# A change to a kernel

A Trainium2 kernel in Tile for eight cores. Each change is traced through the code before it is run; then its result is given, and at the end why.

## The inputs

From the reference program:

~~~python
D_MODEL = 1024
BATCH = 1
SEQ = 1024
DEPTH = 1
D_MIX = D_MODEL
HEAD_DIM = 64
D_ATTN = D_MIX // 2
N_Q_HEADS = D_ATTN // HEAD_DIM
N_KV_HEADS = 2
Q_PER_KV = N_Q_HEADS // N_KV_HEADS
WINDOW = 128
BLOCK = WINDOW
D_SSM = D_MIX - D_ATTN
SSM_GROUP = 16
N_SSM_GROUPS = D_SSM // SSM_GROUP
STATE = 64
D_KV = N_KV_HEADS * HEAD_DIM
D_IN = D_ATTN + 2 * D_KV + D_SSM
D_FF = ((8 * D_MODEL // 3 + 127) // 128) * 128
N_MOD = 9
EPS = 1e-6
kernel_name = "hybrid_swa_sinks_s5_macaron_sandwich_adaln"
~~~

The reference program's inputs, by name, type and shape, before any split over the cores:

~~~text
x: bfloat16 [1, 1024, 1024]
c: bfloat16 [1, 1024]
w_ada: bfloat16 [1, 1024, 9216]
b_ada: bfloat16 [1, 9216]
g_pre_ff1: bfloat16 [1, 1024]
g_post_ff1: bfloat16 [1, 1024]
w1_gate: bfloat16 [1, 1024, 2816]
w1_up: bfloat16 [1, 1024, 2816]
w1_down: bfloat16 [1, 2816, 1024]
g_pre_mix: bfloat16 [1, 1024]
g_post_mix: bfloat16 [1, 1024]
w_in: bfloat16 [1, 1024, 1280]
attn_sinks: bfloat16 [1, 8]
ssm_a_re: bfloat16 [1, 32, 64]
ssm_a_im: bfloat16 [1, 32, 64]
ssm_log_step: bfloat16 [1, 32]
ssm_b_re: bfloat16 [1, 32, 64, 16]
ssm_b_im: bfloat16 [1, 32, 64, 16]
ssm_c_re: bfloat16 [1, 32, 16, 64]
ssm_c_im: bfloat16 [1, 32, 16, 64]
ssm_d: bfloat16 [1, 512]
ssm_w_glu: bfloat16 [1, 512, 512]
ssm_b_glu: bfloat16 [1, 512]
g_attn_out: bfloat16 [1, 512]
g_ssm_out: bfloat16 [1, 512]
w_out: bfloat16 [1, 1024, 1024]
g_pre_ff2: bfloat16 [1, 1024]
g_post_ff2: bfloat16 [1, 1024]
w2_gate: bfloat16 [1, 1024, 2816]
w2_up: bfloat16 [1, 1024, 2816]
w2_down: bfloat16 [1, 2816, 1024]
~~~

## The kernel

This version passes the check below. Parts that the changes do not touch are left out, as marked.

~~~python
import numpy as np
import ml_dtypes
from concourse import bass, mybir
from concourse.libnrt import (
    PhysicalAddress,
    get_dma_mask_from_physical,
    logical_to_physical_core_id,
)
BF = mybir.dt.bfloat16
F32 = mybir.dt.float32
ACT = mybir.ActivationFunctionType
ALU = mybir.AluOpType
AX = mybir.AxisListType
ET = mybir.EngineType
EPS = 1e-6
# ... lines 16 to 42 left out
def _constants():
    bf = ml_dtypes.bfloat16
    ident = np.eye(128, dtype=np.float32)
# ... lines 46 to 49 left out
    selu = np.zeros((16, 8, 128), np.float32)
    for tj in range(8):
        for h in range(16):
            selu[h, tj, tj * 16 + h] = 1.0
    selu = selu.reshape(16, 1024).astype(bf)
# ... lines 55 to 58 left out
    bias = np.zeros((128, 8, 256), np.float32)
# ... lines 60 to 62 left out
    bias = bias.reshape(128, 2048).astype(bf)
# ... lines 64 to 71 left out
def _phys(rank_global, node):
    return logical_to_physical_core_id(rank_global, node & 1, trn_type="TRN2")
# ... lines 74 to 76 left out
def _kernel(tc, ins, outs):
    nc = tc.nc
    V, S, G, PE, SP = nc.vector, nc.scalar, nc.gpsimd, nc.tensor, nc.sync
# ... lines 80 to 85 left out
    def after(inst, dep):
        tc.add_manual_dep(
            inst.ins, dep.ins.name,
            mybir.DependencyInfo(mybir.DependencyClass.Sync, mybir.DependencyReason.DATA),
            reason="throttle",
        )
# ... lines 92 to 98 stand in the diff
        def psum():
            return pp.tile([128, 512], F32, tag="ps", name="ps")
        def flat(t):
            return t[:].rearrange("p a b -> p (a b)")
        adar1 = cp.tile([128, 128], BF, name="adar1")
        adar2 = cp.tile([128, 4, 128], BF, name="adar2")
        recv = cp.tile([128, 1024], BF, name="recv")
        kvp = cp.tile([128, 256], BF, name="kvp")
        rcv16 = cp.tile([48, 8, 512], BF, name="rcv16")
        urcv = rcv16[0:16]
        yrcv = rcv16[32:48]
        h3 = cp.tile([128, 2, 8, 128], BF, name="h3")
        x_own = cp.tile([128, 1024], BF, name="x_own")
# ... lines 112 to 114 left out
        S.dma_start(out=csb[:], in_=ins["c"].rearrange("o p -> p o"), allow_slow_non_contiguous=True)
        S.dma_start(out=w_ada[0][:, 0:2048], in_=ins["w_ada"][0][:, 0:2048])
        for arm in tc.SwitchCoreId([ET.SP], n=512):
# ... lines 118 to 121 left out
        cbf = cp.tile([128, 144], BF, name="cbf")
        S.dma_start(out=cbf[:], in_=d_small[:])
        ident = cbf[:, 0:128]
        sel16 = cbf[:, 128:144]
        g1r = cp.tile([8, 128], BF, name="g1r")
        S.dma_start(out=g1r[:], in_=ins["g_pre_ff1"][0].rearrange("(j c) -> j c", c=128))
        badar = cp.tile([16, 5, 128], BF, name="badar")
        V.memset(badar[:], 0.0)
        cc_cm = tc.collective(
            replica_groups=[list(range(8))],
            sems=8,
            shared_outs=[adar1[:], adar2[:], recv[:], kvp[:], rcv16[:], h3[:]],
        )
        with cc_cm as cc:
            (s_ada1, s_ada2, s_f1, s_kv, s_u, s_y, s_h3, s_f2) = cc.sems
            def p2p(dst_rank_of, o_ap, i_ap, sem, n_eng=16):
                for arm in tc.SwitchCoreId([ET.Pool], n=512):
                    lg = int(arm.logical)
                    base, me = lg - lg % 8, lg % 8
# ... lines 141 to 147 left out
                    cc.remote_dma(
                        o_ap, i_ap, remote_sem=sem,
# ... lines 150 to 172 left out
            def load_gu(pref, ci, dep=None):
                c0, n = CHUNKS[ci]
                tiles = []
                for nm in ("gate", "up"):
                    t = wp.tile([128, 8, n], BF, tag="w", name=f"w{nm}")
                    wdma(t[:], ins[f"{pref}_{nm}"][0, :, c0 : c0 + n].rearrange("(k p) n -> p k n", p=128), dep)
                    tiles.append(t)
                return tiles
            def load_dn(pref, ci, dep=None):
                f0, n = DCHUNKS[ci]
                t = wp.tile([128, 4, 1024], BF, tag="w", name="wdn")
                wdma(t[:, 0:n, :],
                     ins[f"{pref}_down"][0, f0 * 128 : (f0 + n) * 128, :].rearrange("(f p) n -> p f n", p=128), dep)
                return t
            w1gu = [load_gu("w1", 0)]
            eps_t = cp.tile([128, 1], F32, name="eps_t")
            V.memset(eps_t[:], EPS)
            cwin = cp.tile([128, 31], BF, name="cwin")
            V.memset(cwin[:], 0.0)
            adas2 = cp.tile([16, 4, 128], BF, name="adas2")
# ... lines 193 to 198 stand in the diff
                nst[0] += 1
                return st[:, nst[0] - 1 : nst[0]]
            cact = cp.tile([128, 2], F32, name="cact")
            S.activation(cact[:, 0:1], csb[:], ACT.Tanh, scale=0.5)
            V.tensor_scalar(cact[:, 1:2], cact[:, 0:1], 1.0, 0.5, ALU.add, ALU.mult)
            V.tensor_tensor(cwin[:, 15:16], cact[:, 1:2], csb[:], ALU.mult)
            def ada_group(ps_ap, g, n):
                for j in range(n):
                    col = (g * 16 + j) * 128
# ... lines 208 to 215 left out
            cc.remote_dma_broadcast_einops(adar1[:], adas1[:], remote_sem=s_ada1, repeat="R j c -> S (R j) c")
            cc.wait_inc(s_ada1, 16, acquire=[adar1[:]])
# ... lines 218 to 228 left out
            stu = wp.tile([128, 8, 512], BF, tag="w", name="stu")
# ... lines 230 to 232 left out
            wkg = wp.tile([128, 4096], BF, tag="w", name="wkg")
# ... lines 234 to 236 left out
            wdma(w_glu, ins["ssm_w_glu"][0].rearrange("(k p) n -> p k n", p=128))
            w_o = []
            for hf in range(2):
# ... lines 240 to 247 stand in the diff
                if nm != "g_pre_ff1":
                    G.dma_start(out=rows[r0 : r0 + n, :], in_=ins[nm][0].rearrange("(j c) -> j c", c=128))
                r0 += n
            for nm in ("ssm_a_re", "ssm_a_im"):
                G.dma_start(out=rows[r0 : r0 + 4, :].rearrange("g (t p) -> g t p", t=2),
                            in_=ins[nm][0].unsqueeze(1).to_broadcast([4, 2, 64]))
# ... lines 254 to 261 left out
            for hf, (na, nb) in enumerate((("ssm_b_re", "ssm_b_im"), ("ssm_b_im", "ssm_b_re"))):
                for k, nm in enumerate((na, nb)):
                    G.dma_start(out=bst[k * 64 : k * 64 + 64, hf],
                                in_=ins[nm][0].rearrange("g p h -> p g h"))
            cst = cp.tile([64, 2, 128], BF, name="cst")
            for hf, (na, nb) in enumerate((("ssm_c_re", "ssm_c_im"), ("ssm_c_im", "ssm_c_re"))):
# ... lines 268 to 278 stand in the diff
            G.dma_start(out=selu[:].rearrange("p a b -> p (a b)"), in_=d_selu[:])
            biast = cp.tile([128, 8, 256], BF, name="biast")
# ... lines 281 to 302 stand in the diff
            a1 = cp.tile([128, 8], F32, name="a1")
            sh1 = cp.tile([128, 8], F32, name="sh1")
            gv1 = cp.tile([128, 8], F32, name="gv1")
            ps = psum()
            PE.matmul(ps[:, 16:24], lhsT=g1r[:], rhs=cbf[0:8, 0:8], start=True, stop=True)
# ... lines 308 to 311 left out
            def modulate_T(xb, dg, dst_of_k, a_t, sh_t):
                for hf in range(2):
                    ps = psum()
                    for kk in range(4):
                        k = hf * 4 + kk
                        PE.matmul(ps[:, kk * 128 : kk * 128 + 128], lhsT=xb[:, k * 128 : k * 128 + 128],
                                  rhs=dg[:], start=True, stop=True)
# ... lines 319 to 325 stand in the diff
                            S.activation(dst_of_k(k), src, ACT.Identity,
                                         scale=a_t[:, k : k + 1], bias=sh_t[:, k : k + 1])
# ... lines 328 to 333 stand in the diff
                    ci, mi = MT_OF[m]
                    ps = psum()
                    for b in range(2):
                        for k in range(8):
                            PE.matmul(ps[:, b * 256 : b * 256 + 256],
                                      lhsT=wgu[ci][b][:, k, mi * 128 : mi * 128 + 128],
                                      rhs=hT[:, :, k, :], start=(k == 0), stop=(k == 7))
                    th = sb.tile([128, 256], F32, tag="th", name="th", bufs=2)
# ... lines 342 to 348 stand in the diff
            def ff_dn(act, wdn, tt, hf, stop=True):
                ps = psum()
                for f in range(11):
                    PE.matmul(ps[:], lhsT=act[:, f, tt * 128 : tt * 128 + 128],
                              rhs=wdn[f // 4][:, f % 4, hf * 512 : hf * 512 + 512],
                              start=(f == 0), stop=(stop and f == 10))
                return ps
            HS = [slice(0, 512), slice(512, 1024)]
            def ff_down(act, wdn, sem, gaB, fill=()):
                fill = list(fill) + [None] * 4
                snd = sb.tile([128, 1024], BF, tag="snd", name="snd")
                p0 = ff_dn(act, wdn, 0, 0)
                S.copy(snd[:, 0:512], p0[:])
                if fill[0]:
                    fill[0]()
                p1 = ff_dn(act, wdn, 0, 1)
                V.tensor_copy(snd[:, 512:1024], p1[:])
                p2p(lambda me: me ^ 1, recv[:], snd[:], sem)
# ... lines 367 to 402 stand in the diff
            def filler(m):
                def add(fn):
                    fillers.setdefault(m, []).append(fn)
                    return fn
                return add
            for _g in range(1, 5):
                @filler(_g + 1)
                def _(g=_g):
# ... lines 411 to 417 stand in the diff
                    adar2[:].rearrange("p g c -> p (g c)"), adas2[:].rearrange("p g c -> p (g c)"),
                    remote_sem=s_ada2, repeat="R j f -> S (R j) f")
                cc.wait_inc(s_ada2, 16, acquire=[adar2[:]])
# ... lines 421 to 431 stand in the diff
            def _():
                ps = psum()
                mc = [mod_cols(ps, 16 * g, adar2[:, g, :]) for g in range(4)]
                for nm, gsh, osh, gsc, osc, gv in (("2", 1, 8, 2, 0, GP2), ("3", 3, 0, 3, 8, GP3)):
                    sh = cp.tile([128, 8], F32, name="sh" + nm)
                    a = cp.tile([128, 8], F32, name="a" + nm)
                    V.tensor_copy(sh[:], mc[gsh - 1][:, osh : osh + 8])
# ... lines 439 to 446 stand in the diff
                    for kk in range(4):
                        j = o + hf * 4 + kk
# ... lines 449 to 458 stand in the diff
                return cp.tile(shape, dt, name=name)
            dt_, zr, fq, t4, f8, den, l1, CR, CI = (vt(n_, P4) for n_ in
# ... lines 461 to 463 left out
            mag, LR, LI, ph, pr_, phc = (vt(n_, T17) for n_ in ("mag", "LR", "LI", "ph", "pr_", "phc"))
            SINT, COST, RT = (vt(n_, [128, 4, 128]) for n_ in ("SINT", "COST", "RT"))
# ... lines 466 to 468 left out
            CLp = vt("CLp", [128, 4, 16, 16], BF)
            CLs = vt("CLs", [128, 4, 8, 16], BF)
            W1T = vt("W1T", [128, 2, 4, 8, 16], BF)
            sgn_m = vt("sgn_m", [128, 1])
            bgl = vt("bgl", P4)
            GC = vt("GC", [128, 4, 129], BF)
            GS = vt("GS", [128, 4, 129], BF)
# ... lines 476 to 482 left out
            def _():
                ps = psum()
                PE.matmul(ps[:, 0:64], lhsT=rows[:], rhs=cbf[0:64, 0:64], start=True, stop=True)
                V.tensor_copy(vecs[:], ps[:, 0:64])
                S.activation(dt_[:], lst[:], ACT.Exp)
                V.tensor_tensor(zr[:], vecs[:, ARE : ARE + 4], dt_[:], ALU.mult)
                V.tensor_tensor(fq[:], vecs[:, AIM : AIM + 4], dt_[:], ALU.mult)
                V.tensor_scalar(fq[:], fq[:], INV_2PI, None, ALU.mult)
                V.tensor_scalar(t4[:], fq[:], MAGIC, MAGIC, ALU.add, ALU.subtract)
                V.tensor_tensor(fq[:], fq[:], t4[:], ALU.subtract)
                V.tensor_scalar(f8[:], fq[:], 8.0, None, ALU.mult)
                V.tensor_scalar(t4[:], f8[:], MAGIC, MAGIC, ALU.add, ALU.subtract)
                V.tensor_tensor(f8[:], f8[:], t4[:], ALU.subtract)
            @filler(3)
            def _():
# ... lines 498 to 515 left out
            def _():
                V.tensor_tensor(LR[:], LR[:], mag[:], ALU.mult)
                V.tensor_tensor(LI[:], LI[:], mag[:], ALU.mult)
                V.tensor_scalar(SINT[:], SINT[:], sg, None, ALU.mult)
                V.tensor_copy(RT[:], mag[:, :, 8:9].to_broadcast([128, 4, 128]))
                V.memset(RT[:, :, 0:1], 0.0)
# ... lines 522 to 572 left out
            def cprods(g):
                cprod(CLp[:, g, 7:16, :], 0, 9, g, C1, C2, ALU.add)
                cprod(CLs[:, g], 1, 8, g, C2, C1, ALU.subtract)
                cprod(W1T[:, 0, g], 9, 8, g, BB1, BB2, ALU.add)
                cprod(W1T[:, 1, g], 9, 8, g, BB2, BB1, ALU.subtract)
            for _m in (7, 8):
                @filler(_m)
                def _(m=_m):
                    cprods(m - 7)
            def run_fillers(m):
                for fn in fillers.get(m, ()):
# ... lines 584 to 633 stand in the diff
            kvo = cp.tile([128, 256], BF, name="kvo")
            ps = psum()
            for k in range(8):
                PE.matmul(ps[:, 0:128], lhsT=w_kv[:, k, 0:128], rhs=h2[:, k, :], start=(k == 0), stop=(k == 7))
            for k in range(8):
                PE.matmul(ps[:, 128:256], lhsT=h2[:, k, :], rhs=w_kv[:, k, 128:256], start=(k == 0), stop=(k == 7))
            S.copy(kvo[:], ps[:, 0:256])
            p2p(lambda me: (me + 1) % 8, kvp[:], kvo[:], s_kv, n_eng=8)
            cc.wait_inc(s_kv, 8, acquire=[kvp[:]])
            qT = cp.tile([128, 4, 128], BF, name="qT")
            ps = psum()
            for i in range(4):
                for k in range(8):
                    wv = w_q[:, k, i].rearrange("p v d -> p (v d)")
# ... lines 648 to 667 stand in the diff
            V.tensor_tensor(xr[:], psx[:], flat(COST), ALU.mult)
            V.tensor_tensor(xs[:], pss[:], flat(SINT), ALU.mult)
# ... lines 670 to 727 stand in the diff
                        PE.matmul(ps[:, (e * 2 + jb_) * 128 : (e * 2 + jb_) * 128 + 128],
# ... lines 729 to 738 stand in the diff
                for jb_, kvt in ((0, kvp), (1, kvo)):
                    PE.matmul(ps[:, h * 64 : h * 64 + 64], lhsT=pT[:, h, jb_, :],
                              rhs=kvt[:, 128 + kv * 64 : 192 + kv * 64], start=(jb_ == 0), stop=(jb_ == 1))
            at = cp.tile([128, 8, 64], BF, name="at")
            V.tensor_tensor(at[:], ps[:].rearrange("p (h d) -> p h d", h=8),
# ... lines 744 to 752 stand in the diff
                PE.matmul(ps[:, k * 128 : k * 128 + 128], lhsT=atf[:, k * 128 : k * 128 + 128], rhs=dga[:],
                          start=True, stop=True)
# ... lines 755 to 770 stand in the diff
                    PE.matmul(psg[:, o * 128 : o * 128 + 128], lhsT=w_glu[:, k, o * 128 : o * 128 + 128],
                              rhs=yT[:, k, :], start=(k == 0), stop=(k == 3))
            psm = [psum(), psum()]
            for hf in range(2):
                for k in range(4):
                    PE.matmul(psm[hf][:], lhsT=aT[:, k, :], rhs=w_o[0][:, k, HS[hf]],
                              start=(k == 0), stop=(k == 3))
            mixa = sb.tile([128, 1024], F32, tag="f", name="mixa", bufs=2)
            thg = xs[:].rearrange("p (a b) -> p a b", a=4)
# ... lines 780 to 786 stand in the diff
            V.tensor_tensor(sq[:], sT[:], sT[:], ALU.mult)
            S.copy(mixa[:, 0:512], psm[0][:])
            V.tensor_copy(mixa[:, 512:1024], psm[1][:])
            ps = psum()
            for k in range(4):
                PE.matmul(ps[:, 0:1], lhsT=sq[:, k, :], rhs=onesb[:], start=(k == 0), stop=(k == 3))
            psm = [psum(), psum()]
            for hf in range(2):
                for k in range(4):
# ... lines 796 to 840 stand in the diff
~~~

## The check

Each version is built for the chip and then run in the instruction-level simulator with its race detector on. The run must end, and the outputs must be finite and agree with the reference within bounds. A version can fail by a data race, a semaphore race, a deadlock, NaN or inf, wrong values, a read of memory that it has not written, or a refusal by the build. The simulator fills memory that was never written with NaN and refuses most reads of bytes that still belong to an earlier tile. Tile gives a tile its slot at its first write; tiles of one tag take their slots in the order in which the code first writes them, while other ready work may be reordered; a deadlock over slots is found when the kernel is built.

## Change 1, to the kernel above

~~~diff
--- before.py
+++ after.py
@@ -92,7 +92,7 @@
         return inst
     with (
         tc.tile_pool(name="const", bufs=1) as cp,
-        tc.tile_pool(name="wts", bufs=11) as wp,
+        tc.tile_pool(name="wts", bufs=9) as wp,
         tc.tile_pool(name="work", bufs=1) as sb,
         tc.tile_pool(name="psum", bufs=8, space=bass.MemoryType.PSUM) as pp,
     ):
@@ -193,6 +193,8 @@
             V.memset(adas2[:], 0.0)
             rows = cp.tile([64, 128], BF, name="rows")
             V.memset(rows[:], 0.0)
+            gp16 = cp.tile([16, 3, 128], BF, name="gp16")
+            V.memset(gp16[:], 1.0)
             st = cp.tile([128, 40], F32, name="st")
             nst = [0]
             def stat():
@@ -240,8 +242,9 @@
                 t = wp.tile([128, 4, 1024], BF, tag="w", name="w_o")
                 wdma(t[:], ins["w_out"][0, hf * 512 : hf * 512 + 512, :].rearrange("(k p) n -> p k n", p=128))
                 w_o.append(t)
-            w_u = wp.tile([128, 8, 4, 8, 16], BF, tag="w", name="w_u")
-            w_q = wp.tile([128, 8, 4, 2, 64], BF, tag="w", name="w_q")
+            w_u = wp.tile([128, 8, 4, 8, 16], BF, tag="wu", name="w_u", bufs=1)
+            w_q = wp.tile([128, 8, 4, 2, 64], BF, tag="wq", name="w_q", bufs=1)
+            w2gu = [load_gu("w2", i) for i in range(3)]
             r0 = 0
             for nm, n in (("g_pre_ff1", 8), ("g_pre_mix", 8), ("g_pre_ff2", 8),
                           ("g_attn_out", 4), ("g_ssm_out", 4), ("ssm_b_glu", 4)):
@@ -268,11 +271,9 @@
                 for k, nm in enumerate((na, nb)):
                     G.dma_start(out=cst[:, hf, k * 64 : k * 64 + 64],
                                 in_=ins[nm][0].rearrange("g h p -> (g h) p"))
-            gpost = {}
-            gpt = wp.tile([128, 4, 1024], BF, tag="w", name="gpt")
             for gi, nm in enumerate(("g_post_ff1", "g_post_mix", "g_post_ff2")):
-                gpost[nm] = gpt[:, gi]
-                G.dma_start(out=gpost[nm], in_=ins[nm][:].to_broadcast([128, 1024]))
+                o = (0, 8, 0)[gi]
+                G.dma_start(out=gp16[o : o + 8, gi, :], in_=ins[nm][0].rearrange("(j c) -> j c", c=128))
             sinkb = cp.tile([128, 8], BF, name="sinkb")
             G.dma_start(out=sinkb[:], in_=ins["attn_sinks"][:].to_broadcast([128, 8]))
             selu = cp.tile([16, 8, 128], BF, name="selu")
@@ -281,22 +282,36 @@
             G.dma_start(out=biast[:].rearrange("p a b -> p (a b)"), in_=d_bias[:])
             junk = sb.tile([128, 1024], BF, tag="junk", name="junk")
             rw = cp.tile([128, 4], F32, name="rw")
-            def rstd_of(src, dst, scale=1.0, mul=1.0):
-                S.activation(rw[:, 0:1], src, ACT.Ln, scale=scale, bias=eps_t[:])
-                S.activation(dst, rw[:, 0:1], ACT.Exp, scale=-0.5)
+            I32 = mybir.dt.int32
+            ri = cp.tile([128, 4], I32, name="ri")
+            def newton(y, v, t, dst, c):
+                V.tensor_scalar(t, y, y, v, ALU.mult, ALU.mult)
+                V.scalar_tensor_tensor(dst, t, -c, y, ALU.add, ALU.mult)
+            def rstd_bits(src, dst, col=0, scale=1.0):
+                v, y, t = vn[:, 3 * col : 3 * col + 1], vn[:, 3 * col + 1 : 3 * col + 2], vn[:, 3 * col + 2 : 3 * col + 3]
+                V.tensor_scalar(v, src, scale, EPS, ALU.mult, ALU.add)
+                V.tensor_scalar(ri[:, col : col + 1], v.bitcast(I32), 1, None, ALU.logical_shift_right)
+                V.tensor_scalar(y.bitcast(I32), ri[:, col : col + 1], -1.0, 1597463007.0, ALU.mult, ALU.add)
+                newton(y, v, t, y, 3.0)
+                newton(y, v, t, dst, 12.0)
+            vn = cp.tile([128, 12], F32, name="vn")
+            def rstd_act(v, dst):
+                S.activation(rw[:, 2:3], v, ACT.Abs_reciprocal_sqrt)
+                newton(rw[:, 2:3], v, rw[:, 3:4], dst, 3.0)
             def warm(func):
                 S.activation(rw[:, 1:2], eps_t[:], func)
-            def diag_of(r_ap):
+            def diag_of(r_ap, f):
                 dg = sb.tile([128, 128], BF, tag="diag", name="diag", bufs=2)
-                V.tensor_scalar(dg[:], ident, r_ap, None, ALU.mult)
+                V.tensor_scalar(dg[:], ident, r_ap, f, ALU.mult, ALU.mult)
                 return dg
             dgs = []
+            sx = []
             for i, xt in enumerate((x_own, x_par)):
                 a, b = stat(), stat()
                 S.activation(junk[:], xt[:], ACT.Square, scale=1.0 / 32.0, accum_out=a)
-                rstd_of(a, b)
-                dgs.append(diag_of(b))
-            warm(ACT.Tanh)
+                rstd_bits(a, b, i)
+                dgs.append(diag_of(b, 0.0625))
+                sx.append(a)
             def mod_cols(ps, col, src):
                 PE.matmul(ps[:, col : col + 16], lhsT=src, rhs=sel16, start=True, stop=True)
                 return ps[:, col : col + 16]
@@ -319,7 +334,7 @@
                     for kk in range(4):
                         k = hf * 4 + kk
                         src = ps[:, kk * 128 : kk * 128 + 128]
-                        if kk % 2 == 0:
+                        if hf == 0:
                             V.tensor_scalar(dst_of_k(k), src, a_t[:, k : k + 1], sh_t[:, k : k + 1],
                                             ALU.mult, ALU.add)
                         else:
@@ -328,6 +343,7 @@
             h1 = cp.tile([128, 2, 8, 128], BF, name="h1")
             for i, xt in ((1, x_own), (0, x_par)):
                 modulate_T(xt, dgs[1 - i], lambda k, i=i: h1[:, i, k, :], a1, sh1)
+            last_act = [None]
             def ff_gu(hT, wgu, mid=None):
                 act = sb.tile([128, 11, 256], BF, tag="act", name="act", bufs=2)
                 for m in range(11):
@@ -342,7 +358,7 @@
                     S.activation(th[:], ps[:, 0:256], ACT.Tanh, scale=0.5)
                     t1 = sb.tile([128, 256], F32, tag="t1", name="t1", bufs=2)
                     V.scalar_tensor_tensor(t1[:], th[:], 1.0, ps[:, 0:256], ALU.add, ALU.mult)
-                    V.tensor_tensor(act[:, m, :], t1[:], ps[:, 256:512], ALU.mult)
+                    last_act[0] = V.tensor_tensor(act[:, m, :], t1[:], ps[:, 256:512], ALU.mult)
                     if mid is not None:
                         mid(m)
                 return act
@@ -367,36 +383,53 @@
                 cc.wait_inc(sem, 16, acquire=[recv[:]])
                 if fill[1]:
                     fill[1]()
-                warm(ACT.Ln)
+                warm(ACT.Abs_reciprocal_sqrt)
                 own = [ff_dn(act, wdn, 1, 0, False)]
                 if fill[2]:
                     fill[2]()
-                own.append(ff_dn(act, wdn, 1, 1, False))
-                for hf in range(2):
-                    PE.matmul(own[hf][:], lhsT=ident, rhs=recv[:, HS[hf]], start=False, stop=True)
+                ps = psum()
+                for f in range(11):
+                    PE.matmul(ps[:], lhsT=act[:, f, 128:256], rhs=wdn[f // 4][:, f % 4, HS[1]],
+                              start=(f == 0), stop=False)
+                    if f == 4:
+                        PE.matmul(own[0][:], lhsT=ident, rhs=recv[:, HS[0]], start=False, stop=True)
+                PE.matmul(ps[:], lhsT=ident, rhs=recv[:, HS[1]], start=False, stop=True)
+                own.append(ps)
                 return own
-            def post_norm(srcs, sq_scale, gaB, res, x_out, xb=None):
+            def post_norm(srcs, sq_scale, gaB, res, s_res, x_out, xb=None):
                 g = sb.tile([128, 1024], F32, tag="f", name="g", bufs=2)
                 ss = [stat(), stat()]
+                sg_ = [stat(), stat()]
+                junk2 = sb.tile([128, 1024], BF, tag="snd", name="junk2")
+                sxg = [stat(), stat()]
                 for hf in range(2):
                     S.activation(junk[:, HS[hf]], srcs[hf][:], ACT.Square, scale=sq_scale, accum_out=ss[hf])
                     V.tensor_tensor(g[:, HS[hf]], srcs[hf][:], gaB[:, HS[hf]], ALU.mult)
-                r = stat()
-                V.tensor_tensor(ss[0], ss[0], ss[1], ALU.add)
-                rstd_of(ss[0], r)
-                for hf in range(2):
-                    V.scalar_tensor_tensor(x_out[:, HS[hf]], g[:, HS[hf]], r, res[:, HS[hf]], ALU.mult, ALU.add)
+                    if xb is not None:
+                        S.activation(junk[:, HS[hf]], g[:, HS[hf]], ACT.Square, scale=1.0 / 32.0, accum_out=sg_[hf])
+                        V.scalar_tensor_tensor(junk2[:, HS[hf]], g[:, HS[hf]], 1.0 / 512.0, res[:, HS[hf]],
+                                               ALU.mult, ALU.mult, accum_out=sxg[hf])
+                v, r = stat(), stat()
+                V.tensor_scalar(v, ss[0], ss[1], EPS, ALU.add, ALU.add)
+                rstd_act(v, r)
                 if xb is None:
+                    for hf in range(2):
+                        V.scalar_tensor_tensor(x_out[:, HS[hf]], g[:, HS[hf]], r, res[:, HS[hf]], ALU.mult, ALU.add)
                     return None
-                s2 = [stat(), stat()]
-                for hf in range(2):
-                    S.activation(junk[:, HS[hf]], x_out[:, HS[hf]], ACT.Square, scale=1.0 / 32.0, accum_out=s2[hf])
-                V.tensor_copy(xb[:, HS[0]], x_out[:, HS[0]])
-                V.tensor_copy(xb[:, HS[1]], x_out[:, HS[1]])
-                r2 = stat()
-                V.tensor_tensor(s2[0], s2[0], s2[1], ALU.add)
-                rstd_of(s2[0], r2)
-                return diag_of(r2)
+                w, u, ms, r2 = stat(), stat(), stat(), stat()
+                V.tensor_scalar(sg_[0], sg_[0], sg_[1], r, ALU.add, ALU.mult)
+                V.tensor_tensor(sxg[0], sxg[0], sxg[1], ALU.add)
+                V.tensor_tensor(u, sg_[0], sxg[0], ALU.add)
+                V.tensor_scalar(ms, u, r, s_res, ALU.mult, ALU.add)
+                V.tensor_scalar(w, ms, EPS, EPS, ALU.add, ALU.max)
+                V.scalar_tensor_tensor(xb[:, HS[0]], g[:, HS[0]], r, res[:, HS[0]], ALU.mult, ALU.add)
+                rstd_act(w, r2)
+                dg = diag_of(r2, -0.5)
+                V.scalar_tensor_tensor(xb[:, HS[1]], g[:, HS[1]], r, res[:, HS[1]], ALU.mult, ALU.add)
+                def later():
+                    for hf in range(2):
+                        V.scalar_tensor_tensor(x_out[:, HS[hf]], g[:, HS[hf]], r, res[:, HS[hf]], ALU.mult, ALU.add)
+                return dg, ms, later
             vecs = cp.tile([128, 64], F32, name="vecs")
             GP1, GP2, GP3, GAT, GSM, BGL, ARE, AIM, DCO = 0, 8, 16, 24, 28, 32, 36, 40, 44
             fillers = {}
@@ -411,7 +444,13 @@
                     n = 16 if g < 4 else 8
                     ps = psum()
                     ada_group(ps[0:16, 0:128], g, n)
-                    V.tensor_tensor(adas2[0:n, g - 1, :], ps[0:n, 0:128], badar[0:n, g, :], ALU.add)
+                    if g == 3:
+                        V.tensor_tensor(adas2[0:n, g - 1, :], ps[0:n, 0:128], badar[0:n, g, :], ALU.add)
+                    else:
+                        gi = {1: 0, 2: 1, 4: 2}[g]
+                        tmp = sb.tile([16, 128], F32, tag="tmp", name="tmp", bufs=2)
+                        V.tensor_tensor(tmp[0:n, :], ps[0:n, 0:128], badar[0:n, g, :], ALU.add)
+                        V.tensor_tensor(adas2[0:n, g - 1, :], tmp[0:n, :], gp16[0:n, gi, :], ALU.mult)
             @filler(5)
             def _():
                 cc.remote_dma_broadcast_einops(
@@ -421,11 +460,6 @@
                 for arm in tc.SwitchCoreId([ET.Pool], n=512):
                     if int(arm.logical) % 8 == 0:
                         G.memset(biast[:, :, 0:128], NEG)
-            for _m in range(7, 11):
-                @filler(_m)
-                def _(m=_m):
-                    for k in range((m - 7) * 2, (m - 7) * 2 + 2):
-                        S.copy(w_u[:, k], stu[:, k, :].rearrange("p (s m a) -> p m s a", s=8, m=4))
             mods = {}
             gaB = {}
             @filler(9)
@@ -439,8 +473,8 @@
                     V.scalar_tensor_tensor(a[:], mc[gsc - 1][:, osc : osc + 8], 1.0, vecs[:, gv : gv + 8],
                                            ALU.add, ALU.mult)
                     mods[nm] = (a, sh)
-            def make_gaB(nm, g, o, fac, gp):
-                t = cp.tile([128, 1024], BF, name="gaB" + nm)
+            def make_gaB(nm, g, o, fac):
+                t = sb.tile([128, 1024], BF, tag="gaB", name="gaB" + nm, bufs=2)
                 gaB[nm] = t
                 for hf in range(2):
                     ps = psum()
@@ -449,10 +483,7 @@
                         PE.matmul(ps[:, kk * 128 : kk * 128 + 128],
                                   lhsT=sel16[:, j : j + 1].to_broadcast([128, 128]),
                                   rhs=adar2[:, g - 1, :], start=True, stop=True)
-                    V.scalar_tensor_tensor(t[:, HS[hf]], ps[:], fac, gpost[gp][:, HS[hf]], ALU.mult, ALU.mult)
-            @filler(10)
-            def _():
-                make_gaB("1", 1, 0, 0.25, "g_post_ff1")
+                    S.mul(t[:, HS[hf]], ps[:], fac)
             sg = fcst[:, 145:146]
             P4 = [128, 4]
             def vt(name, shape, dt=F32):
@@ -584,50 +615,56 @@
                     fn()
             act1 = ff_gu(h1, w1gu, run_fillers)
             def fill_a():
+                make_gaB("1", 1, 0, 0.25 * -0.5)
+                for k in range(4):
+                    S.copy(w_u[:, k], stu[:, k, :].rearrange("p (s m a) -> p m s a", s=8, m=4))
+                cprods(2)
+            def fill_b():
+                for k in range(4, 8):
+                    S.copy(w_u[:, k], stu[:, k, :].rearrange("p (s m a) -> p m s a", s=8, m=4))
                 for k in range(8):
                     V.tensor_copy(w_q[:, k], stq[:, k, :].rearrange("p (v i d) -> p i v d", v=2, i=4))
-                make_gaB("2", 2, 8, 1.0, "g_post_mix")
-            def fill_b():
-                cprods(2)
                 cprods(3)
             def fill_c():
-                make_gaB("3", 4, 0, 0.25, "g_post_ff2")
+                for v in range(2):
+                    ps = psum()
+                    for g in range(4):
+                        PE.matmul(ps[:, g * 128 : g * 128 + 128],
+                                  lhsT=W1T[:, v, g].rearrange("p a b -> p (a b)"), rhs=ident, start=True, stop=True)
+                    S.copy(W1[:, v].rearrange("p a b -> p (a b)"), ps[:])
+                make_gaB("2", 2, 8, -0.5)
                 for k in range(4):
                     G.tensor_scalar(w_o[1][:, k, :], w_o[1][:, k, :], vecs[:, GSM + k : GSM + k + 1], None, ALU.mult)
+            W1 = vt("W1", [128, 2, 4, 128], BF)
             own = ff_down(act1, w1dn, s_f1, None, (fill_a, fill_b, fill_c))
             x1 = cp.tile([128, 1024], F32, name="x1")
             xb = sb.tile([128, 1024], BF, tag="xb", name="xb")
-            W1 = vt("W1", [128, 2, 4, 128], BF)
             MT = vt("MT", [128, 4, 128], BF)
-            psw = []
-            for v in range(2):
-                ps = psum()
-                psw.append(ps)
-                for g in range(4):
-                    PE.matmul(ps[:, g * 128 : g * 128 + 128],
-                              lhsT=W1T[:, v, g].rearrange("p a b -> p (a b)"), rhs=ident, start=True, stop=True)
             psmt = psum()
             for g in range(4):
                 for tj in range(8):
                     PE.matmul(psmt[:, g * 128 : g * 128 + 128],
                               lhsT=Bpad[:, g, 112 - 16 * tj : 240 - 16 * tj],
                               rhs=CLp[:, g, 7 - tj : 15 - tj, :], start=(tj == 0), stop=(tj == 7))
-            dg = post_norm(own, 1.0 / 64.0, gaB["1"], x_own, x1, xb)
+            dg, ms1, later = post_norm(own, 1.0 / 64.0, gaB["1"], x_own, sx[0], x1, xb)
             h2 = cp.tile([128, 8, 128], BF, name="h2")
             modulate_T(xb, dg, lambda k: h2[:, k, :], *mods["2"])
-            for v in range(2):
-                S.copy(W1[:, v].rearrange("p a b -> p (a b)"), psw[v][:])
-            ps = psum()
-            for m in range(4):
-                for k in range(8):
-                    wv = w_u[:, k, m].rearrange("p s a -> p (s a)")
-                    PE.matmul(ps[:, m * 128 : m * 128 + 128], lhsT=wv, rhs=h2[:, k, :],
-                              start=(k == 0), stop=(k == 7))
+            warm(ACT.Exp)
             uT = cp.tile([128, 512], BF, name="uT")
-            V.tensor_copy(uT[:, 0:256], ps[:, 0:256])
-            S.copy(uT[:, 256:512], ps[:, 256:512])
+            for hf in range(2):
+                ps = psum()
+                for m in (2 * hf, 2 * hf + 1):
+                    for k in range(8):
+                        wv = w_u[:, k, m].rearrange("p s a -> p (s a)")
+                        PE.matmul(ps[:, (m % 2) * 128 : (m % 2) * 128 + 128], lhsT=wv, rhs=h2[:, k, :],
+                                  start=(k == 0), stop=(k == 7))
+                if hf == 0:
+                    V.tensor_copy(uT[:, 0:256], ps[:, 0:256])
+                else:
+                    S.copy(uT[:, 256:512], ps[:, 0:256])
             cc.remote_dma_broadcast_einops(urcv, uT[:], remote_sem=s_u, rearrange="R (S a) f -> S a R f")
             cc.wait_inc(s_u, 16, acquire=[urcv])
+            later()
             for g in range(4):
                 V.scalar_tensor_tensor(MT[:, g, :], ident, vecs[:, DCO + g : DCO + g + 1],
                                        psmt[:, g * 128 : g * 128 + 128], ALU.mult, ALU.add)
@@ -648,20 +685,56 @@
                     PE.matmul(ps[:, i * 128 : i * 128 + 128], lhsT=wv, rhs=h2[:, k, :],
                               start=(k == 0), stop=(k == 7))
             S.mul(flat(qT), ps[:], 0.125)
-            psu = psum()
-            for m in range(4):
-                for tj in range(8):
-                    rv = urcv[:, :, m * 128 + tj : m * 128 + 128 : 8]
-                    PE.matmul(psu[:, m * 128 : m * 128 + 128], lhsT=selu[:, tj, :], rhs=rv,
-                              start=(tj == 0), stop=(tj == 7))
+            p = sb.tile([128, 8, 256], BF, tag="act", name="p", bufs=2)
+            ngm = cp.tile([128, 8], F32, name="ngm")
+            nsk = cp.tile([128, 8], F32, name="nsk")
+            den8 = cp.tile([128, 8], F32, name="den8")
+            es = cp.tile([128, 8], F32, name="es")
+            V.tensor_scalar(nsk[:], sinkb[:], -1.0, None, ALU.mult)
+            def scores_mm(hh):
+                ps = psum()
+                PE.matmul(ps[:], lhsT=ident, rhs=biast[:, hh * 2 : hh * 2 + 2, :].rearrange("p a b -> p (a b)"),
+                          start=True, stop=False)
+                for e in range(2):
+                    h = hh * 2 + e
+                    kv, i = h // 4, h % 4
+                    lo = kv * 64
+                    PE.matmul(ps[:, e * 256 + 128 : e * 256 + 256], lhsT=qT[lo : lo + 64, i, :],
+                              rhs=kvo[lo : lo + 64, 0:128], start=False, stop=False)
+                    PE.matmul(ps[:, e * 256 : e * 256 + 128], lhsT=qT[lo : lo + 64, i, :],
+                              rhs=kvp[lo : lo + 64, 0:128], start=False, stop=(e == 1))
+                return ps
+            def scores_max(hh, ps):
+                sl = slice(hh * 2, hh * 2 + 2)
+                V.tensor_reduce(ngm[:, sl], ps[:].rearrange("p (e j) -> p e j", e=2), AX.X, ALU.max, negate=True)
+                V.tensor_tensor(ngm[:, sl], ngm[:, sl], nsk[:, sl], ALU.min)
+            def scores_exp(hh, ps):
+                for e in range(2):
+                    h = hh * 2 + e
+                    S.activation(p[:, h, :], ps[:, e * 256 : e * 256 + 256], ACT.Exp,
+                                 bias=ngm[:, h : h + 1], accum_out=den8[:, h : h + 1])
             U = cp.tile([128, 4, 128], BF, name="U")
-            V.tensor_copy(flat(U)[:, 0:256], psu[:, 0:256])
-            S.copy(flat(U)[:, 256:512], psu[:, 256:512])
+            def sel_mm(hf):
+                psu = psum()
+                for m in (2 * hf, 2 * hf + 1):
+                    for tj in range(8):
+                        rv = urcv[:, :, m * 128 + tj : m * 128 + 128 : 8]
+                        PE.matmul(psu[:, (m % 2) * 128 : (m % 2) * 128 + 128], lhsT=selu[:, tj, :], rhs=rv,
+                                  start=(tj == 0), stop=(tj == 7))
+                (V.tensor_copy if hf == 0 else S.copy)(flat(U)[:, hf * 256 : hf * 256 + 256], psu[:, 0:256])
+            sps = [scores_mm(0), scores_mm(1)]
+            scores_max(0, sps[0])
+            scores_exp(0, sps[0])
+            scores_max(1, sps[1])
+            scores_exp(1, sps[1])
+            sel_mm(0)
+            sel_mm(1)
             psx, pss = psum(), psum()
             for v, p_ in ((0, psx), (1, pss)):
                 for m in range(4):
                     PE.matmul(p_[:, m * 128 : m * 128 + 128], lhsT=W1[:, v, m, :], rhs=U[:, m, :],
                               start=True, stop=True)
+            sps += [scores_mm(2), scores_mm(3)]
             xr = sb.tile([128, 512], F32, tag="xr", name="xr")
             xs = cp.tile([128, 512], F32, name="xs")
             gs = cp.tile([128, 512], F32, name="gs")
@@ -670,58 +743,24 @@
             V.tensor_tensor(xr[:], xr[:], xs[:], ALU.add)
             V.tensor_tensor_scan(gs[:], flat(RT), xr[:], 0.0, ALU.mult, ALU.add)
             gs3 = gs[:].rearrange("p (a b) -> p a b", a=4)
+            psy = psum()
             V.tensor_tensor(GC[:, :, 1:129], gs3, COST[:], ALU.mult)
             V.scalar_tensor_tensor(GS[:, :, 1:129], gs3, -1.0, SINT[:], ALU.mult, ALU.mult)
-            p = sb.tile([128, 8, 256], BF, tag="act", name="p", bufs=2)
-            mx = cp.tile([128, 8], F32, name="mx")
-            ngm = cp.tile([128, 8], F32, name="ngm")
-            den8 = cp.tile([128, 8], F32, name="den8")
-            es = cp.tile([128, 8], F32, name="es")
-            for hh in range(4):
-                ps = psum()
-                PE.matmul(ps[:], lhsT=ident, rhs=biast[:, hh * 2 : hh * 2 + 2, :].rearrange("p a b -> p (a b)"),
-                          start=True, stop=False)
-                for e in range(2):
-                    h = hh * 2 + e
-                    kv, i = h // 4, h % 4
-                    lo = kv * 64
-                    PE.matmul(ps[:, e * 256 : e * 256 + 128], lhsT=qT[lo : lo + 64, i, :],
-                              rhs=kvp[lo : lo + 64, 0:128], start=False, stop=False)
-                    PE.matmul(ps[:, e * 256 + 128 : e * 256 + 256], lhsT=qT[lo : lo + 64, i, :],
-                              rhs=kvo[lo : lo + 64, 0:128], start=False, stop=(e == 1))
-                sl = slice(hh * 2, hh * 2 + 2)
-                V.tensor_reduce(mx[:, sl], ps[:].rearrange("p (e j) -> p e j", e=2), AX.X, ALU.max)
-                V.tensor_tensor(mx[:, sl], mx[:, sl], sinkb[:, sl], ALU.max)
-                V.tensor_scalar(ngm[:, sl], mx[:, sl], -1.0, None, ALU.mult)
-                for e in range(2):
-                    h = hh * 2 + e
-                    S.activation(p[:, h, :], ps[:, e * 256 : e * 256 + 256], ACT.Exp,
-                                 bias=ngm[:, h : h + 1], accum_out=den8[:, h : h + 1])
-                if hh == 1:
-                    psy = psum()
-                    for m in range(4):
-                        o = psy[:, m * 128 : m * 128 + 128]
-                        PE.matmul(o, lhsT=MT[:, m, :], rhs=U[:, m, :], start=True, stop=False)
-                        PE.matmul(o, lhsT=CLp[:, m, 8:16, :], rhs=GC[:, m, 0:128], start=False, stop=False)
-                        PE.matmul(o, lhsT=CLs[:, m], rhs=GS[:, m, 0:128], start=False, stop=True)
-            V.tensor_tensor(es[:], sinkb[:], mx[:], ALU.subtract)
+            for hh in (2, 3):
+                scores_max(hh, sps[hh])
+                scores_exp(hh, sps[hh])
+            V.tensor_tensor(es[:], ngm[:], sinkb[:], ALU.add)
             S.activation(es[:], es[:], ACT.Exp)
+            warm(ACT.Gelu_apprx_tanh)
             V.tensor_tensor(den8[:], den8[:], es[:], ALU.add)
             V.reciprocal(den8[:], den8[:])
-            yg = cp.tile([128, 4, 128], BF, name="yg")
-            S.activation(flat(yg), psy[:], ACT.Gelu_apprx_tanh)
-            ps = psum()
             for m in range(4):
-                PE.matmul(ps[:, m * 128 : m * 128 + 128], lhsT=yg[:, m, :], rhs=ident, start=True, stop=True)
-            ysn = cp.tile([128, 8, 4, 16], BF, name="ysn")
-            ysv = ps[:].rearrange("p (m j h) -> p j m h", m=4, j=8)
-            V.tensor_copy(ysn[:, 0:4], ysv[:, 0:4])
-            S.copy(ysn[:, 4:8], ysv[:, 4:8])
-            cc.remote_dma_broadcast_einops(yrcv, ysn[:].rearrange("p a b c -> p (a b c)"),
-                                           remote_sem=s_y, rearrange="R (S a) f -> S a R f")
-            cc.wait_inc(s_y, 16, acquire=[yrcv])
+                o = psy[:, m * 128 : m * 128 + 128]
+                PE.matmul(o, lhsT=MT[:, m, :], rhs=U[:, m, :], start=True, stop=False)
+                PE.matmul(o, lhsT=CLp[:, m, 8:16, :], rhs=GC[:, m, 0:128], start=False, stop=False)
+                PE.matmul(o, lhsT=CLs[:, m], rhs=GS[:, m, 0:128], start=False, stop=True)
             pT = sb.tile([128, 8, 2, 128], BF, tag="act", name="pT", bufs=2)
-            for hh in range(4):
+            def p_transpose(hh):
                 ps = psum()
                 for e in range(2):
                     for jb_ in range(2):
@@ -729,10 +768,23 @@
                                   lhsT=p[:, hh * 2 + e, jb_ * 128 : jb_ * 128 + 128], rhs=ident,
                                   start=True, stop=True)
                 dst = pT[:, hh * 2 : hh * 2 + 2].rearrange("p a b c -> p (a b c)")
-                if hh % 2 == 0:
-                    S.copy(dst, ps[:])
-                else:
-                    V.tensor_copy(dst, ps[:])
+                (S.copy if hh % 2 else V.tensor_copy)(dst, ps[:])
+            yg = cp.tile([128, 4, 128], BF, name="yg")
+            S.activation(flat(yg), psy[:], ACT.Gelu_apprx_tanh)
+            p_transpose(0)
+            ysn = cp.tile([128, 8, 4, 16], BF, name="ysn")
+            for hf in range(2):
+                ps = psum()
+                for m in (2 * hf, 2 * hf + 1):
+                    PE.matmul(ps[:, (m % 2) * 128 : (m % 2) * 128 + 128], lhsT=yg[:, m, :], rhs=ident,
+                              start=True, stop=True)
+                ysv = ps[:, 0:256].rearrange("p (m j h) -> p j m h", m=2, j=8)
+                (V.tensor_copy if hf == 0 else S.copy)(ysn[:, :, 2 * hf : 2 * hf + 2, :], ysv)
+            cc.remote_dma_broadcast_einops(yrcv, ysn[:].rearrange("p a b c -> p (a b c)"),
+                                           remote_sem=s_y, rearrange="R (S a) f -> S a R f")
+            cc.wait_inc(s_y, 16, acquire=[yrcv])
+            for hh in range(1, 4):
+                p_transpose(hh)
             ps = psum()
             for h in range(8):
                 kv = h // 4
@@ -744,9 +796,8 @@
                             den8[:].unsqueeze(2).to_broadcast([128, 8, 64]), ALU.mult)
             sa, ra = stat(), stat()
             S.activation(junk[:, 0:512], flat(at), ACT.Square, scale=float(512.0 ** -0.5), accum_out=sa)
-            rstd_of(sa, ra)
-            warm(ACT.Tanh)
-            dga = diag_of(ra)
+            rstd_bits(sa, ra, 2)
+            dga = diag_of(ra, 0.0625)
             ps = psum()
             atf = flat(at)
             for k in range(4):
@@ -755,16 +806,16 @@
             aT = cp.tile([128, 4, 128], BF, name="aT")
             for k in range(4):
                 S.mul(aT[:, k, :], ps[:, k * 128 : k * 128 + 128], vecs[:, GAT + k : GAT + k + 1])
-            ps = psum()
-            psv = ps[:].rearrange("p (i c j) -> p i j c", i=4, j=8)
-            for tj in range(8):
-                for r in range(8):
-                    lo = (r % 2) * 64
-                    PE.matmul(psv[lo : lo + 64, r // 2, tj, :], lhsT=yrcv[:, r, tj * 64 : tj * 64 + 64],
-                              rhs=cbf[32:48, 32:48], start=True, stop=True)
             yT = cp.tile([128, 4, 128], BF, name="yT")
-            V.tensor_copy(flat(yT)[:, 0:256], ps[:, 0:256])
-            S.copy(flat(yT)[:, 256:512], ps[:, 256:512])
+            for hf in range(2):
+                ps = psum()
+                psv = ps[:, 0:256].rearrange("p (i c j) -> p i j c", i=2, j=8)
+                for tj in range(8):
+                    for r in range(4 * hf, 4 * hf + 4):
+                        lo = (r % 2) * 64
+                        PE.matmul(psv[lo : lo + 64, (r // 2) % 2, tj, :], lhsT=yrcv[:, r, tj * 64 : tj * 64 + 64],
+                                  rhs=cbf[32:48, 32:48], start=True, stop=True)
+                (V.tensor_copy if hf == 0 else S.copy)(flat(yT)[:, hf * 256 : hf * 256 + 256], ps[:, 0:256])
             psg = psum()
             for o in range(4):
                 for k in range(4):
@@ -780,7 +831,7 @@
             for o in range(4):
                 S.activation(thg[:, o, :], psg[:, o * 128 : o * 128 + 128], ACT.Tanh, scale=0.5,
                              bias=bgl[:, o : o + 1])
-            warm(ACT.Ln)
+            warm(ACT.Abs_reciprocal_sqrt)
             sT = cp.tile([128, 4, 128], BF, name="sT")
             sq = cp.tile([128, 4, 128], BF, name="sq")
             V.scalar_tensor_tensor(sT[:], thg, 1.0, yT[:], ALU.add, ALU.mult)
@@ -796,45 +847,47 @@
                     PE.matmul(psm[hf][:], lhsT=sT[:, k, :], rhs=w_o[1][:, k, HS[hf]],
                               start=(k == 0), stop=(k == 3))
             rs, rs2 = stat(), stat()
-            rstd_of(ps[:, 0:1], rs, scale=0.25 / 512.0)
-            V.tensor_scalar(rs2, rs, 0.5, None, ALU.mult)
+            rstd_bits(ps[:, 0:1], rs, 3, scale=0.25 / 512.0)
+            V.tensor_scalar(rs2, rs, 0.03125, None, ALU.mult)
             mixf = sb.tile([128, 1024], F32, tag="f", name="mixf", bufs=2)
             for hf in range(2):
                 V.scalar_tensor_tensor(mixf[:, HS[hf]], psm[hf][:], rs2, mixa[:, HS[hf]], ALU.mult, ALU.add)
             x2 = cp.tile([128, 1024], F32, name="x2")
-            dg = post_norm([mixf[:, HS[0]], mixf[:, HS[1]]], 1.0 / 32.0, gaB["2"], x1, x2, xb)
+            dg, _, later2 = post_norm([mixf[:, HS[0]], mixf[:, HS[1]]], 1.0 / 32.0, gaB["2"], x1, ms1, x2, xb)
             modulate_T(xb, dg, lambda k: h3[:, 1, k, :], *mods["3"])
             p2p(lambda me: me ^ 1, h3[:, 0], h3[:, 1], s_h3)
             cc.wait_inc(s_h3, 16, acquire=[h3[:, 0]])
             warm(ACT.Tanh)
-            w2gu = [load_gu("w2", i) for i in range(3)]
-            w2dn = [load_dn("w2", i) for i in range(3)]
-            act2 = ff_gu(h3, w2gu)
+            later2()
+            w2dn = []
+            def mid2(m):
+                if m < 3:
+                    w2dn.append(load_dn("w2", m, last_act[0]))
+                if m == 5:
+                    make_gaB("3", 4, 0, 0.25 * -0.5)
+            act2 = ff_gu(h3, w2gu, mid2)
             own = ff_down(act2, w2dn, s_f2, None)
             x3 = x_par
-            post_norm(own, 1.0 / 64.0, gaB["3"], x2, x3)
+            post_norm(own, 1.0 / 64.0, gaB["3"], x2, None, x3)
         fins = [wp.tile([128, 4, 1024], BF, tag="w", name="fin") for _ in range(2)]
         with tc.collective(
-            replica_groups=[list(range(8))], sems=1, shared_outs=[t[:] for t in fins]
+            replica_groups=[list(range(8))], sems=8, shared_outs=[t[:] for t in fins]
         ) as cc2:
-            (s_fin,) = cc2.sems
+            s_fin = cc2.sems
             for arm in tc.SwitchCoreId([ET.Pool, ET.SP], n=512):
                 lg = int(arm.logical)
                 base, me = lg - lg % 8, lg % 8
                 pd = _phys(base, arm.node_id_4)
-                cc2.remote_dma(
-                    fins[me // 4][:, me % 4, :], x3[:], remote_sem=s_fin,
-                    pid=PhysicalAddress.from_phys(pd).pnc, routing_id=arm.pa.rid,
-                    dma_engine_mask=get_dma_mask_from_physical(arm.pa.phys, pd),
-                )
-                if me == 0:
-                    tot = sum(
-                        bin(get_dma_mask_from_physical(_phys(base + q, arm.node_id_4), pd)).count("1")
-                        for q in range(8)
+                if me:
+                    cc2.remote_dma(
+                        fins[me // 4][:, me % 4, :], x3[:], remote_sem=s_fin[me],
+                        pid=PhysicalAddress.from_phys(pd).pnc, routing_id=arm.pa.rid,
+                        dma_engine_mask=get_dma_mask_from_physical(arm.pa.phys, pd),
                     )
-                    cc2.wait_inc(s_fin, tot, acquire=[t[:] for t in fins])
-                    for hf in range(2):
-                        SP.dma_start(
-                            out=out[0, hf * 512 : hf * 512 + 512, :].rearrange("(r p) d -> p r d", p=128),
-                            in_=fins[hf][:],
-                        )
+                else:
+                    cc2.wait_entry_barrier(synchronizes=[t[:] for t in fins])
+                    SP.dma_start(out=out[0, 0:128, :], in_=x3[:])
+                    for q in (1, 2, 3, 4, 5, 6, 7):
+                        n = bin(get_dma_mask_from_physical(_phys(base + q, arm.node_id_4), pd)).count("1")
+                        cc2.wait_inc(s_fin[q], n, acquire=[fins[q // 4][:, q % 4, :]])
+                        SP.dma_start(out=out[0, q * 128 : q * 128 + 128, :], in_=fins[q // 4][:, q % 4, :])
~~~

### Trace

1. Hunks in diff order:
 - `wts` goes from 11 to 9 slots. `w_u` and `w_q` get tags `wu` and `wq`; `w2gu` loads early.
 - `gp16` replaces `gpt`. `rstd_bits`, `rstd_act` and `newton` replace `rstd_of`; `diag_of` takes a factor.
 - `modulate_T` splits engines by `hf`. `last_act` is recorded.
 - `ff_down` interleaves the receive matmul.
 - `post_norm` is rewritten with `junk2` on tag `snd`.
 - Ada groups are multiplied by `gp16`. `gaB` moves to `sb` with two slots.
 - The `w_u` copies and `W1` move into fills.
 - uT, U, ysn and yT split into halves on separate banks. Scores split into mm, max and exp.
 - The final gather uses eight semaphores and an entry barrier.

2. Do 9 slots of tag `w` deadlock? Visible tiles in write order, inferring that the hidden `stq` and the remaining w1 tiles share the tag: w1gu 6, w1dn 3, stu, stq, wkg, w_o 2, w2gu 6, w2dn 3, fin 2. The first nine fill the pool. The six w1gu releases, at m=2, m=6 and m=10, serve stu, stq, wkg, two w_o and the first w2gu tile. The other five w2gu tiles need w1dn (3), stu and stq, which are released by `ff_down` and by `S.copy(w_u[:, k], stu...)` and `V.tensor_copy(w_q[:, k], stq...)` in its fills. None of those readers needs w2gu. The w2dn tiles take wkg and the two w_o, dead before `ff_gu(h3, ...)`; fin takes w2gu. If w_ada also lies in this tag, its tiles are released by the m≤5 fillers, one per extra tile, and the sum still closes. The queue of `wdma` is left out. `w_u` and `w_q` no longer stand in this order, so late writes to them need not queue behind w2gu.

3. Space: two 8 KiB slots go, and two 8 KiB tags come. `gaB` falls from three 2 KiB tiles to two; `gp16` (768 B) and `tmp` (1 KiB) are small. No growth of note.

4. Does `st`, 40 columns, hold every `stat()`? The x loop takes 4. `post_norm` takes 2+2+2+2 = 8, plus 4 with `xb`: 12, 12, 8 = 32. `sa, ra` and `rs, rs2` take 4. The total is 40, and the last slice is 39:40. It fits with nothing spare; the printed lines show no other call.

5. Newton scale. With c=3: t = y²v and dst = (t−3)y = −2·y1. The second pass has y = −2y1, t = 4y1²v, and (t−12)(−2y1) = 8y1(3−y1²v) = 16·y2. So `rstd_bits` gives 16·rstd, and `diag_of(b, 0.0625)`, `diag_of(ra, 0.0625)` and 0.03125 = 0.5/16 undo it. `rstd_act` gives −2·rstd; −0.5 in `diag_of(r2, -0.5)` and in each gaB factor undoes that.

6. Bit trick: the shift is int32 to int32. The subtraction runs in fp32 as the Trainium skill's VectorE page says, exact only below 2^24; near 1e9 the rounding is some 64 units, about 1e-5 of a mantissa, harmless to a seed. `ri` and `vn` are indexed to col 3: `vn[:, 9:12]` of 12, `ri[:, 3:4]` of 4. `vn` is bound before the first call. The operands are [P,1] F32 pointers of one dtype, all starting at partition 0.

7. Mean square of the new x: `sg_` with scale 1/32 sums to mean g². `sxg` with 1/512 gives 2·mean(g·res). `u*r + s_res` = r²·mean g² + 2r·mean(g·res) + mean res². The −0.5 in g and the −2 in r cancel in each product. `sx[0]` is x_own's mean square and is untouched by `rstd_bits`, which writes `v` into vn. `ms1` is a stat column written by the first call and read by the second.

8. Deferred x1: `later()` writes x1 from g, r and x_own after the s_u wait; x1's first read is the second `post_norm`. Tag `f`, two slots: g1, mixa, mixf, g2, g3. mixf needs g1 released, which `later()` does earlier. g2 needs mixa, finished when mixf is formed. g3 needs mixf, last read in the second `post_norm`. `later2()` precedes `ff_gu(h3...)`, so g2 and x2 are in order.

9. `junk2` on tag `snd` with one slot: it is written soon after `p2p(... recv[:], snd[:], sem)`. Could it overwrite snd while the send reads? The wait on `sem` concerns the peer's data, not this send's completion, so safety rests on Tile holding the slot until the send, an accessor of snd, has finished. Tile's release depends on all accessors. The argument list of `cc.remote_dma` is partly left out, so this stays a residual risk. The third call never writes junk2, so it takes no slot.

10. gp16: group 1 gate rows 0–7, group 2 gate rows 8–15, group 4 rows 0–7; offsets `(0, 8, 0)` match the `make_gaB` offsets 0, 8, 0, and the remaining rows are 1.0 from the memset. Partial sums from the cores are each multiplied, which is linear. Shift and scale columns meet ones, or group 3, which skips the product. gaB3 reuses gaB1's slot at m=5 of the second ff, long after its last read.

11. W1T: g=0,1 come from fillers 7 and 8, `cprods(2)` from fill_a and `cprods(3)` from fill_b; fill_c reads afterwards. `W1` is bound before `ff_down` is called. In `ff_down`, `own[0]` gets its receive matmul with stop=True while `ps` accumulates in another bank, so no group clears another's bits.

12. PSUM slots in first-write order: sps0, sps1, psu0, psu1, psx, pss, sps2, sps3 make 8, then psy. psy's first matmul comes after `scores_exp(0..3)`, so slots are free. Each score bank has one start=True over 512 columns; later matmuls accumulate.

13. Softmax: `negate=True` gives −max; min with −sink gives −max(max, sink); `es` = ngm + sink. Correct. Tag `act`: act1, p, pT, act2, with pT in act1's slot and act2 in p's.

14. Halves: uT and U columns use `m % 2`; ysn's slice `2*hf:2*hf+2` matches m=2; yT uses r 0–3 then 4–7 with `(r // 2) % 2`. V and S read different tiles, so different banks.

15. Final gather: q=1..7 each increment `s_fin[q]`, and the wait count is that sender's mask popcount, the same term the old sum used. One increment source per semaphore means no other increment can meet a wait. Slot 0 of fins[0] is neither written nor read, since `x3` goes out directly. Core 0 sends nothing now, and `wait_entry_barrier(synchronizes=...)` stands in its place. x3 and fins are both stored as before to `out`, with rows `q*128` matching rank order.

16. Weighing: no certain fault follows. The riskiest new access is `junk2` over `snd`, closed by Tile's release on all accessors; next are the exact 40 stat columns and the barrier call. The forecast is a pass.

Verdict before the run: it passes the check (chance of passing: 77 in 100).

### Result

The version passed the check.

## Why change 1 passed

A near version deadlocked:

~~~text
concourse.bass_interp.DeadlockException: Deadlock detected!
Tile wup_1361 (needed by I-1362, InstDMACopy from kernel.py::166) is waiting for a slot of tag 'w' of pool 'wts' (bufs=11); all of that tag's slots are held by stq_1344, stu_1342, w_o_1349, w_o_1351, wdn_1336, wdn_1338, wdn_1340, wgate_1355, wgate_1359, wkg_1346, wup_1357.
If the tiles on a line above must be live at the same time, raise bufs= for their tag or give some of them another tag.
Core 0, ins I-1364, InstDMACopy from kernel.py::166 deadlocked waiting for instruction I-1362, InstDMACopy from kernel.py::166 to start in instruction I-1364
[cut]
~~~

From that version to this one:

~~~diff
--- before.py
+++ after.py
@@ -93,5 +93,5 @@
     with (
         tc.tile_pool(name="const", bufs=1) as cp,
-        tc.tile_pool(name="wts", bufs=11) as wp,
+        tc.tile_pool(name="wts", bufs=9) as wp,
         tc.tile_pool(name="work", bufs=1) as sb,
         tc.tile_pool(name="psum", bufs=8, space=bass.MemoryType.PSUM) as pp,
@@ -243,6 +243,6 @@
                 wdma(t[:], ins["w_out"][0, hf * 512 : hf * 512 + 512, :].rearrange("(k p) n -> p k n", p=128))
                 w_o.append(t)
-            w_u = wp.tile([128, 8, 4, 8, 16], BF, tag="w", name="w_u")
-            w_q = wp.tile([128, 8, 4, 2, 64], BF, tag="w", name="w_q")
+            w_u = wp.tile([128, 8, 4, 8, 16], BF, tag="wu", name="w_u", bufs=1)
+            w_q = wp.tile([128, 8, 4, 2, 64], BF, tag="wq", name="w_q", bufs=1)
             w2gu = [load_gu("w2", i) for i in range(3)]
             r0 = 0
@@ -886,4 +886,5 @@
                     )
                 else:
+                    cc2.wait_entry_barrier(synchronizes=[t[:] for t in fins])
                     SP.dma_start(out=out[0, 0:128, :], in_=x3[:])
                     for q in (1, 2, 3, 4, 5, 6, 7):
~~~

The easiest place to break is the early line `w2gu = [load_gu("w2", i) for i in range(3)]`. Its six tiles are first written in the code before `w_u` or `w_q`, because those two are first written by copies in `fill_a` and `fill_b`.

The near version kept both under `tag="w"` with `bufs=11`. Its message lists eleven holders: three wdn, stu, stq, wkg, two w_o, and three tiles numbered as the first w2gu loads. `wup_1361`, the fourth, finds no slot. By the first-write rule, stated with the check, `w_u` and `w_q` stand behind it. Yet stu is freed only by `S.copy(w_u[:, k], ...)` and stq by `V.tensor_copy(w_q[:, k], ...)`.

The message lists the three wdn tiles as held too, and the code gives a likely reason. `cprods(3)` follows the `w_q` copies, the `W1T` matmuls in `fill_c` need it, and the last w1dn matmuls come after them in the code.

Tags `wu` and `wq` with `bufs=1` cut that cycle: the copies get room without queueing behind w2gu. The drop to `bufs=9` pays for their two 8 KiB slots.

In the kernel before the change, w2gu was loaded after the mixer, which protected the shared tag. The near version also lacks the `wait_entry_barrier` line, and its deadlock over `w` slots says nothing about that line (not run alone).

On a chip. No chip run of this version is shown, and a pass in the simulator leaves that open.

The trace in hindsight. Step 2 decided it: it ran the nine slots and saw that `w_u` and `w_q` leaving the order keeps them from queueing behind w2gu. Its inference that the hidden stq and the w1dn tiles share the tag is confirmed by the near message; the tag of stu is printed. The release points m=2, 6 and 10 rest on left-out chunk sizes.

Step 15 is false where it says "x3 and fins are both stored as before": previously core 0 also sent `x3` into `fins` and stored only two halves of `fins`; now it stores `x3` directly and seven slices.

Step 9 rested on the partly unseen send. The pass settles that doubt and the exact 40 `st` columns for the simulator. What the entry barrier does was assumed, and no run isolates it.

To carry over. When loads are moved ahead in a shared slot tag, check whether a tile first written later in that tag is what lets an earlier holder be released. If so, a tag of its own for that tile or enough slots is a cure, and so is leaving the loads after it, as in the kernel before the change.
